# Gated convolution, causal attention and product-key expert layers with layer norms

A Trainium2 kernel in raw Bass, and a series of changes to it. Each change is traced through the code, then its result is given.

The kernel runs a gated depthwise convolution, attention and two product-key expert layers over 256 tokens held as two blocks of 128, with a layer norm after each sublayer. Projections other than the one with `conv_w_in` run on the tensor engine as three passes over high and low parts, which the scalar, vector and pool engines split off. In an expert layer the vector engine takes most of the dots with gathered rows; the rows at the `TURNED` ring positions are transposed and multiplied on the tensor engine. The first half of the expert output is summed row by row by `add`, and the second half by `weigh` through dense mixing weights in `mix`. PSUM is one tensor `ps` of eight banks, and counting semaphores such as `h_taken`, `mix_taken` and `slot_taken` order every reuse of a bank or ring buffer.

## The inputs

The reference program's inputs, by name, type and shape:

~~~text
x: float32 [1, 256, 2048]
conv_w_in: float32 [1, 2048, 4096]
conv_b_in: float32 [1, 4096]
conv_w_dw: float32 [1, 31, 1, 2048]
conv_b_dw: float32 [1, 2048]
conv_ln_g: float32 [1, 2048]
conv_ln_b: float32 [1, 2048]
conv_w_out: float32 [1, 2048, 2048]
conv_b_out: float32 [1, 2048]
attn_w_kv: float32 [2048, 4096]
attn_w_q: float32 [1, 2048, 2048]
attn_w_o: float32 [1, 2048, 2048]
peer_w_q: float32 [2, 2048, 2048]
peer_sub_keys: float32 [2, 8, 2, 128, 128]
peer_u: float32 [2, 16384, 2048]
peer_v: float32 [2, 16384, 2048]
ln_g: float32 [2, 2, 2048]
ln_b: float32 [2, 2, 2048]
~~~

## The kernel

This version passes the check below. Parts that the changes do not touch are left out, as marked.

~~~python
from contextlib import ExitStack
import concourse.bass as bass
from concourse import mybir
F32 = mybir.dt.float32
F32R = mybir.dt.float32r
U32 = mybir.dt.uint32
ALU = mybir.AluOpType
ACT = mybir.ActivationFunctionType
AX_X = mybir.AxisListType.X
P = 128
LN_EPS = 1e-5
TOPK = 16
RING = 4
U_RING = 8
TURNED = (3, 7)
G_RING = 6
D_RING = 4
BATCH = 4
FIRST_ADDS = 16
LN_STEPS = 13
LN_HEAD = 9
HEAD_STEPS = 31
PART_LOGITS = 1
PART_INDEX = 15
PART_STEPS = 18
PILOT = 4
CONV_ORDER = (0, 1, 2, 3, 4, 5, 6, 7, 9, 10, 11, 8, 13, 14, 12, 15)
CH_DIVIDED = (7, 9, 11, 13)
EARLY_HEADS = 5
def build(nc, x, conv_w_in, conv_b_in, conv_w_dw, conv_b_dw, conv_ln_g, conv_ln_b, conv_w_out, conv_b_out,
          attn_w_kv, attn_w_q, attn_w_o, peer_w_q, peer_sub_keys, peer_u, peer_v, ln_g, ln_b, out):
    _, S, D = x.shape
    KC = D // P
    TB = S // P
    W = conv_w_dw.shape[1]
    PAD = W - 1
    HEADS = D // P
    LAYERS, PH, _, NKEY, DQ = peer_sub_keys.shape
    HC = PH * 2
    NEXP = peer_u.shape[1]
    SLOTS = PH * TOPK
    GROUPS = SLOTS // U_RING
    DOTTED = [s for s in range(U_RING) if s not in TURNED]
    NT, ND = len(TURNED), len(DOTTED)
    HALF = D // 2
    TILES = TB * SLOTS
    BATCHES = P // BATCH
    ALPHA = (2.0 * LAYERS) ** 0.25
    SCALE = float(P) ** -0.5
    def head_at(h):
        return HEAD_STEPS * h + (PART_STEPS if h >= EARLY_HEADS else 0)
    def part_at(tb, half):
        n = 2 * tb + half
        return HEAD_STEPS * (PH if n else EARLY_HEADS) + PART_STEPS * n
    Q = D // 512
    PANELS = 8
    assert TB == 2 and KC == 16 and Q == 4 and NKEY == P and DQ == P and HC == KC
    P_OUT, P_WQ = 2 * PANELS, [3 * PANELS, 8 * PANELS]
    P_K, P_V, P_Q, P_O = 4 * PANELS, 5 * PANELS, 6 * PANELS, 7 * PANELS
    HALVES = 2 * PANELS
    def first_half(n):
        return 2 * (n - P_OUT)
    IN_HALVES = 2 * P_OUT
    U_OUT, U_WQ = first_half(P_OUT), [first_half(n) for n in P_WQ]
    U_K, U_V, U_Q, U_O = first_half(P_K), first_half(P_V), first_half(P_Q), first_half(P_O)
    TOKEN_MAJOR = (range(U_OUT, U_OUT + HALVES), range(U_V, U_V + HALVES), range(U_O, U_O + HALVES))
    with ExitStack() as ctx:
        def sb(name, shape, dt=F32):
            return ctx.enter_context(nc.sbuf_tensor(name, shape, dt))
        def sem(name):
            return ctx.enter_context(nc.semaphore(name))
        ps = ctx.enter_context(nc.psum_tensor("ps", [P, 8, 512], F32))
# ... lines 73 to 87 left out
        NB_IN = 2 * KC
# ... lines 89 to 121 left out
        def view(at, *shape):
            n = 1
            for d in shape:
                n *= d
            v = work[:, at:at + n]
            if len(shape) == 2:
                return v.rearrange("p (a b) -> p a b", a=shape[0])
            if len(shape) == 3:
                return v.rearrange("p (a b c) -> p a b c", a=shape[0], b=shape[1])
            return v
# ... lines 132 to 166 left out
        AW = S + P
# ... lines 168 to 218 left out
        v_tab = peer_v.rearrange("l e (c d) -> (l e c) d", c=2)
        def panel_chan(slot):
            return ring[:, slot, :].rearrange("p (c n) -> p c n", c=KC)
        def panel_tok(slot):
            return ring[:, slot, :].rearrange("p (c n) -> p c n", c=2)
        def landed(n):
            if n < P_OUT:
                return n // RING + 1
            return P_OUT // RING + (n - P_OUT) // 2 + 1
        def raw_half(u):
            slot, m = (u // 2) % 2, u % 2
            if any(u in r for r in TOKEN_MAJOR):
                return panel_tok(slot)[:, m, :]
            return panel_chan(slot)[:, :, m * P:(m + 1) * P]
        def half_as(buf, u):
            v = buf[:, u % 2, :]
            return v if any(u in r for r in TOKEN_MAJOR) else v.rearrange("p (c n) -> p c n", c=KC)
        def buffer_free(u):
            return max(IN_HALVES, IN_HALVES + u - 1)
        def u_tile(s):
            return ring[:, s // 2, (s % 2) * D:(s % 2 + 1) * D]
        def turned_banks(h):
            return ps[:, Q + 2 * h:Q + 2 * h + 2, :].rearrange("p a (b c) -> p (a b) c", c=P)
        def add_tile(k):
            if k < 4:
                return work[:, 16384 + k * HALF:16384 + (k + 1) * HALF]
            return more_add[:, k - 4, :]
        def dense_bank(tb, q):
            return Q * tb + q
        def slot_bank(tb):
            return (Q + 2) * tb
        def mix_bank(tb, b):
            return 2 * tb + b
        def add_sum(tb):
            return ps[:, Q * tb:Q * tb + Q // 2, :].rearrange("p a b -> p (a b)")
        def wait_shifted(eng, k):
            if k < KC // 2:
                eng.wait_ge(shifted, k + 1)
            elif k % 4 == 0:
                eng.wait_ge(pool_free, 1 + k // 4 + 1)
            else:
                eng.wait_ge(shifted, KC // 2 + (3 * (k // 4 - 2) + k % 4))
        block = ctx.enter_context(nc.Block())
        @block.sync
        def _(sp):
            for tb in range(TB):
                sp.dma_start(x_tok[:, tb, :], x[0, tb * P:(tb + 1) * P, :]).then_inc(x_loaded, 16)
            def by_columns(w):
                return w.rearrange("(c p) n -> p c n", p=P)
            def load_chan(w, n, col):
                sp.dma_start(panel_chan(n % RING), by_columns(w)[:, :, col:col + 256]).then_inc(panel[n % RING], 16)
            def load_rows(n):
                if n and n % 2 == 0:
                    sp.wait_ge(ln_steps[n - 1], TB * LN_STEPS)
                for i, w in enumerate((ln_g, ln_b)):
                    sp.dma_start(ln_rows[:, i, :], w[n // 2, n % 2:n % 2 + 1, :].partition_broadcast(P)) \
                      .then_inc(rows_loaded, 16)
            def load_keys(layer):
                sp.dma_start(sk_raw, peer_sub_keys[layer].rearrange("h c k d -> k (h c) d")).then_inc(sk_loaded, 16)
# ... lines 278 to 282 left out
            RT = W * KC // 4
# ... lines 284 to 290 left out
            with sp.Fori(1, 2 * PANELS // RING) as i:
                for s in range(RING):
                    sp.wait_ge(proj, 2 * RING * i + (2 * s - 2 * RING + (2 if s % 2 else 3)))
                    sp.dma_start(panel_chan(s), by_columns(w_in)[:, :, bass.ds(i * 512 + ((s % 2) * D + (s // 2) * 256), 256)]) \
                      .then_inc(panel[s], 16)
            def load_split(w, n, p, token_major=False, col=0):
                local = n - P_OUT
                if local < 2:
                    sp.wait_ge(proj, IN_HALVES - 5 + local)
                elif n >= P_K + 2 or n < P_K:
                    sp.wait_ge(w_split, 2 * (local - 1))
                if token_major:
                    to, src = panel_tok(local % 2), by_columns(w)[:, 2 * p:2 * p + 2, col:col + D]
                else:
                    to, src = panel_chan(local % 2), by_columns(w)[:, :, p * 256:p * 256 + 256]
                sp.dma_start(to, src).then_inc(panel[local % 2], 16)
# ... lines 307 to 310 left out
            def load_v(layer):
                rows = peer_v[layer]
                full = NKEY // D_RING - 1
                sp.wait_ge(ln_steps[2 * layer], TB * LN_STEPS)
                with sp.Fori(0, full) as i:
                    for k in range(D_RING):
                        sp.wait_ge(d_used, i * D_RING + (layer * NKEY + k + 1))
                        sp.dma_start(all_v[:, k, :], rows[bass.ds(i * (D_RING * P) + k * P, P), HALF:D]).then_inc(v_all[k], 16)
                sp.wait_ge(mix_taken, 2 + BATCHES * TB * (layer + 1))
                for k in range(D_RING):
                    row = full * D_RING + k
# ... lines 322 to 324 left out
                    if k >= 2:
                        sp.wait_ge(d_used, D_RING + layer * NKEY + row - 1)
                    sp.dma_start(last_v[:, k % 2, :], rows[row * P:(row + 1) * P, HALF:D]).then_inc(v_last[k % 2], 16)
            load_v(0)
            sp.wait_ge(d_used, D_RING + NKEY)
# ... lines 330 to 351 left out
        def _(pool):
# ... lines 353 to 366 left out
            STEPS = 2 * W - 1
            pool.sem_inc(pool_free, 1)
            pool.memset(pool_pad[:, 0:PAD], 0.0).then_inc(pool_steps, STEPS)
            def product(w):
                return pool.tensor_scalar(pool_prod[:, w % 3, :], pool_pad[:, w:w + S], pool_tap[:, w:w + 1], None, ALU.mult)
# ... lines 372 to 397 left out
            def split_half(u):
                pool.wait_ge(w_rounded, u + 1)
                pool.wait_ge(proj, buffer_free(u))
                pool.tensor_tensor(out=half_as(w_lo, u), in0=raw_half(u), in1=half_as(w_hi, u).bitcast(F32),
                                   op=ALU.subtract).then_inc(w_split, 1)
# ... lines 403 to 461 left out
        def _(pe):
# ... lines 463 to 476 left out
            def passes(k, u, hi, lo, cols, x_cols):
                for w, xx in ((w_hi, hi), (w_hi, lo), (w_lo, hi)):
                    yield half_as(w, u)[:, k, cols] if cols is not None else half_as(w, u), xx[:, k, x_cols]
            def multiply_chan(u, j):
                for k in range(KC):
                    for t, (w, xx) in enumerate(passes(k, u, x_hi, x_lo, slice(0, P), slice(0, S))):
                        mm = pe.matmul(ps[:, j, 0:S], w, xx, start=(k == 0 and t == 0), stop=(k == KC - 1 and t == 2))
                mm.then_inc(proj, 1)
            def split_chan(u0, taken0):
                with pe.Fori(0, HALVES // 8) as i:
                    for j in range(8):
                        pe.wait_ge(w_split, i * 8 + (u0 + j + 1))
                        pe.wait_ge(chunk_taken, i * 8 + (taken0 + j + 1))
                        multiply_chan(u0 + j, j)
            def split_tok(u0, hi, lo, ready, add):
                def multiply(k, tb):
                    for q in range(Q):
                        if k == KC - 1 and q:
                            mm.then_inc(bank_sum, 1)
                        for t, (w, xx) in enumerate(passes(k, u0 + k, hi, lo, None, slice(tb * P, (tb + 1) * P))):
                            mm = pe.matmul(ps[:, Q * tb + q, :], xx, w[:, q * 512:(q + 1) * 512],
                                           start=(not add and k == 0 and t == 0), stop=(k == KC - 1 and t == 2),
                                           skip_group_check=True)
                    return mm
# ... lines 501 to 509 left out
            def residual(tb, q):
                return pe.matmul(ps[:, Q * tb + q, :], alpha_ident[:, :], x_tok[:, tb, q * 512:(q + 1) * 512],
                                 start=True, stop=True, skip_group_check=True)
# ... lines 513 to 518 left out
            RT = W * KC // 4
# ... lines 520 to 544 left out
            def residual_bias(tb, q):
                residual(tb, q)
                pe.matmul(ps[:, Q * tb + q, :], ones[0:1, :], bias_row[0:1, q * 512:(q + 1) * 512],
                          start=False, stop=True, skip_group_check=True)
# ... lines 549 to 564 left out
            residual_bias(1, 2)
            split_tok(U_OUT, x_hi, conv_lo, lambda k: pe.wait_ge(conv_split, k + 1), True)
            def peer(layer):
                turn_x(1 + 2 * layer)
# ... lines 569 to 586 left out
                            for tb in range(TB):
                                mm = pe.matmul(ps[:, j, S + tb * P:S + (tb + 1) * P], q_now[:, j, tb * P:(tb + 1) * P],
                                               sk_t[:, bass.ds(i * 8 + j, 1), :].rearrange("p a b -> p (a b)"),
                                               start=True, stop=True)
                            mm.then_inc(score_ready, 1)
                pe.wait_ge(score_taken, 8 + HC * (layer + 1))
                def turn_slots(tb):
                    pe.wait_ge(route[layer], part_at(tb, 1) + PART_INDEX)
                    n = layer * TB + tb
                    pe.wait_ge(mix_taken, 2 + BATCHES * n)
                    for c in range(2):
                        pe.transpose(ps[:, slot_bank(tb), c * P:(c + 1) * P], row_e[:, tb, c, :], ident[:, :])
                    pe.wait_ge(coef_done, n + 1)
                    pe.transpose(ps[:, slot_bank(tb), 2 * P:3 * P], coef[:, tb, :], ident[:, :]).then_inc(slot_ready, 1)
                def mix_pair(tb, i):
                    at = (layer * TB + tb) * BATCHES
                    for b in range(2):
                        pe.wait_ge(hot_ready, i * 2 + (at + b + 1))
                        pe.wait_ge(mix_taken, i * 2 + (at + b + 1))
                        for k in range(BATCH):
                            mm = pe.matmul(ps[:, mix_bank(tb, b), k * P:(k + 1) * P], hot_2[:, b, k, :], hot_1[:, b, k, :], start=True, stop=True)
                        mm.then_inc(mix_ready, 1)
                def turn_dot_x(tb):
                    for h in range(2):
                        for c in range(KC // 2):
                            k = h * (KC // 2) + c
                            mm = pe.transpose(turned_banks(h)[:, c, :], x_tok[:, tb, k * P:(k + 1) * P], ident[:, :])
                        mm.then_inc(dot_x_turned, 1)
                    pe.wait_ge(dot_x_taken, 2 * (layer * TB + tb + 1))
                def turned_dots(tb, i):
                    base = (layer * TB + tb) * GROUPS
                    for e, s in enumerate(TURNED):
# ... lines 619 to 621 left out
                            pe.wait_ge(u_taken, i * (2 * NT) + (2 * n + h + 1))
                            for c in range(KC // 2):
                                k = h * (KC // 2) + c
                                mm = pe.transpose(turned_banks(h)[:, c, :], u_tile(s)[:, k * P:(k + 1) * P], ident[:, :])
                            mm.then_inc(u_turned, 1)
                        pe.wait_ge(h_taken, i * NT + (n + 1))
                        for h in range(2):
                            pe.wait_ge(u_taken, i * (2 * NT) + (2 * n + h + 3))
                            for c in range(KC // 2):
                                mm = pe.matmul(ps[:, 2 + e, 0:P], u_chan[:, h, c, :], x_dot[:, h * (KC // 2) + c, :],
                                               start=(h == 0 and c == 0), stop=(h == 1 and c == KC // 2 - 1), skip_group_check=True)
                            mm.then_inc(h_steps, 1)
                turn_dot_x(0)
                with pe.Fori(0, GROUPS) as i:
                    turned_dots(0, i)
                turn_dot_x(1)
                turned_dots(1, 0)
                turn_slots(0)
                turned_dots(1, 1)
                with pe.Fori(0, GROUPS - 2) as i:
                    mix_pair(0, i)
                    turned_dots(1, i + 2)
                with pe.Fori(GROUPS - 2, BATCHES // 2) as i:
                    mix_pair(0, i)
                turn_slots(1)
                for tb in range(TB):
                    for q in range(Q // 2):
                        mm = residual(tb, q)
                    mm.then_inc(x_scaled, 1)
                with pe.Fori(0, BATCHES // 2) as i:
                    mix_pair(1, i)
                pe.wait_ge(mix_taken, 2 + BATCHES * TB * (layer + 1))
                for tb in range(TB):
                    for q in range(Q // 2, Q):
                        residual(tb, q)
                def weigh(row, tile):
                    for tb in range(TB):
                        for q in range(Q // 2, Q):
                            mm = pe.matmul(ps[:, dense_bank(tb, q), :], mix[tb][:, row, :], tile[:, q * 512 - HALF:(q + 1) * 512 - HALF],
                                           start=False, stop=True, skip_group_check=True)
                    return mm
                full = NKEY // D_RING - 1
                for i in range(full):
                    for k in range(D_RING):
                        pe.wait_ge(v_all[k], (layer * full + i + 1) * 16)
                        weigh(i * D_RING + k, all_v[:, k, :]).then_inc(d_used, 1)
                for k in range(D_RING):
                    pe.wait_ge(v_last[k % 2], (2 * layer + k // 2 + 1) * 16)
                    mm = weigh(full * D_RING + k, last_v[:, k % 2, :]).then_inc(d_used, 1)
            peer(0)
            turn_x(2)
            pe.wait_ge(x_split, 16)
# ... lines 674 to 677 left out
            for t in range(-2, HEADS + 3):
# ... lines 679 to 688 left out
                if 0 <= t + 1 < HEADS:
# ... lines 690 to 693 left out
                    pe.matmul(ps[:, h % 2, 0:S], k_t[:, h, 0:P], q_t[:, h, :], start=True, stop=True)
                    pe.matmul(ps[:, h % 2, S:AW], k_t[:, h, P:S], q_t[:, h, P:S], start=True, stop=True).then_inc(z_ready, 1)
                if 0 <= t - 3:
                    h = t - 3
# ... lines 698 to 703 left out
                    pe.matmul(ps[:, b, P:S], v_tok[:, 1, h * P:(h + 1) * P], att[:, h % 5, S:AW],
                              start=False, stop=True, skip_group_check=True).then_inc(o_ready, 1)
                if 0 <= t - 1 < HEADS:
                    h = t - 1
# ... lines 708 to 713 left out
                    pe.matmul(ps[:, b, S:AW], tri[:, :], soft[:, h % 3, S:AW], start=True, stop=True,
                              skip_group_check=True).then_inc(rest_ready, 1)
            for b in range(6):
                if b == 4:
# ... lines 718 to 722 left out
        def _(act):
# ... lines 724 to 727 left out
            def take_x(n):
                for b in range(8):
                    tb, j = b // Q, b % Q
                    act.wait_ge(xt_ready, 8 * n + b + 1)
                    to = x_hi if n else x_chan
                    act.activation(to[:, 4 * j:4 * j + 4, tb * P:(tb + 1) * P],
                                   ps[:, b, :].rearrange("p (a b) -> p a b", a=4), ACT.Copy).then_inc(xt_taken, 1)
            def norm(n, tb):
                if tb == 0 or n % 2:
                    act.preload_act_table(ACT.Sqrt)
                v = lnv[:, tb, :]
                act.wait_ge(ln_steps[n], LN_STEPS * tb + 6)
                act.activation(v[:, 1:2], v[:, 0:1], ACT.Sqrt).then_inc(ln_act[n], 1)
            def round_half(u):
                if u % 2 == 0:
                    n = P_OUT + u // 2
                    act.wait_ge(panel[n % 2], 16 * landed(n))
                act.wait_ge(proj, buffer_free(u))
                act.activation(half_as(w_hi, u), raw_half(u), ACT.Copy).then_inc(w_rounded, 1)
            def exp_of(layer, tb, half):
                act.wait_ge(route[layer], part_at(tb, half) + PART_LOGITS)
                part = logits[:, half * (PH // 2):(half + 1) * (PH // 2), :]
                act.activation(part, part, ACT.Exp).then_inc(route_exp, 1)
            take_x(0)
            act.wait_ge(vec_t, 1)
            act.activation(vec[:, :], ps[:, 6, 0:NB_IN + 3 * KC], ACT.Copy).then_inc(vec_taken, 1)
            act.wait_ge(vec_t, 2)
            act.activation(taps[:, :], ps[:, 7, 0:W * KC], ACT.Copy).then_inc(vec_taken, 1)
            act.wait_ge(vec_taken, 2)
            with act.Fori(0, KC // 4) as i:
# ... lines 758 to 777 left out
            def swish(k):
                act.wait_ge(ch_steps, CH_DIVIDED[k // 4])
                act.activation(conv[:, k, :], conv[:, k, :], ACT.Silu, scale=vec[:, NB_IN + KC + k:NB_IN + KC + k + 1],
                               bias=vec[:, NB_IN + 2 * KC + k:NB_IN + 2 * KC + k + 1]).then_inc(ch_act, 1)
                act.wait_ge(ch_act, 2 * k + 2)
                act.activation(x_hi[:, k, :], conv[:, k, :], ACT.Copy).then_inc(ch_act, 1)
            for k in range(4):
                swish(k)
# ... lines 786 to 789 left out
            def peer(layer):
# ... lines 791 to 795 left out
                for j in range(4):
                    act.wait_ge(sk_ready, 4 * layer + j + 1)
                    act.activation(sk_t[:, 4 * j:4 * j + 4, :], ps[:, j, :].rearrange("p (a b) -> p a b", a=4),
                                   ACT.Copy).then_inc(sk_taken, 1)
                for c in range(0, HC, 2):
                    for m in range(c, c + 2):
                        act.wait_ge(proj, 2 * P_WQ[layer] + m + 1)
                        if m >= 8:
                            act.wait_ge(score_ready, HC * layer + m - 7)
                        act.activation(q_now[:, m % 8, :], ps[:, m % 8, 0:S], ACT.Copy).then_inc(chunk_taken, 1)
                        if m + 2 < HALVES:
                            round_half(U_WQ[layer] + m + 2)
                    for m in range(c, c + 2):
                        act.wait_ge(score_ready, HC * layer + m + 1)
                        act.activation(score[:, :, m * NKEY:(m + 1) * NKEY],
                                       ps[:, m % 8, S:2 * S].rearrange("p (t k) -> p t k", t=TB), ACT.Copy).then_inc(score_taken, 1)
                    if c == 2 * EARLY_HEADS:
                        exp_of(layer, 0, 0)
                def take_slots(tb):
                    n = layer * TB + tb
                    act.wait_ge(u_used, ND * (1 + (n + 1) * GROUPS))
                    act.wait_ge(h_taken, NT * (1 + (n + 1) * GROUPS))
                    act.activation(coef[:, tb, :], coef[:, tb, :], ACT.Gelu).then_inc(gelu_done, 1)
                    act.wait_ge(slot_ready, n + 1)
                    act.activation(by_slot[:, tb, :, :], ps[:, slot_bank(tb), 0:3 * P].rearrange("p (a b) -> p a b", a=3), ACT.Copy) \
                       .then_inc(slot_taken, 1)
                def take_mix(tb, i, b):
                    at = (layer * TB + tb) * BATCHES
                    act.wait_ge(mix_ready, i * 2 + (at + b + 1))
                    act.activation(mix[tb][:, :, bass.ds(i * (2 * BATCH) + b * BATCH, BATCH)],
                                   ps[:, mix_bank(tb, b), :].rearrange("p (k a) -> p a k", k=BATCH), ACT.Copy).then_inc(mix_taken, 1)
                def weigh_hot(tb, i, b):
                    for k in range(BATCH):
                        last = act.activation(hot_1[:, b, k, :], hot_1[:, b, k, :], ACT.Copy,
                                              scale=by_slot[:, tb, 2, bass.ds(i * (2 * BATCH) + (b * BATCH + k), 1)])
                    last.then_inc(hot_ready, 1)
                def take_dot_x(tb):
                    for h in range(2):
                        act.wait_ge(dot_x_turned, 2 * (layer * TB + tb) + h + 1)
                        act.activation(x_dot[:, h * (KC // 2):(h + 1) * (KC // 2), :], turned_banks(h), ACT.Copy).then_inc(dot_x_taken, 1)
                def take_turned(tb, i):
                    for e in range(NT):
                        n = (layer * TB + tb) * GROUPS * NT + e
                        for h in range(2):
                            act.wait_ge(u_turned, i * (2 * NT) + (2 * NT + 2 * n + h + 1))
                            act.sem_inc(act_tick, 1)
                            act.wait_ge(h_steps, i * (2 * NT) + (2 * n + h + 1))
                            act.sem_inc(act_tick, 1)
                            act.activation(u_chan[:, h, :, :], turned_banks(h), ACT.Copy).then_inc(u_taken, 1)
                take_dot_x(0)
                exp_of(layer, 0, 1)
# ... lines 847 to 855 left out
                take_slots(0)
                act.wait_ge(slot_taken, layer * TB + 1)
                take_turned(1, 1)
                made = layer * TB * 2 * BATCHES
                def weigh_pair(i):
                    for b in range(2):
                        act.wait_ge(hot_made, i * 4 + (made + 2 * b + 2))
                        weigh_hot(0, i, b)
                        if b:
                            take_mix(0, i, 0)
                    take_mix(0, i, 1)
# ... lines 867 to 871 left out
                take_slots(1)
                act.wait_ge(slot_taken, layer * TB + 2)
                made = (layer * TB + 1) * 2 * BATCHES
                with act.Fori(0, BATCHES // 2) as i:
# ... lines 876 to 887 left out
            for u in range(U_K + 2, U_Q + 2):
                round_half(u)
                c = u - 2
                if c < U_V:
                    act.wait_ge(proj, IN_HALVES + c + 1)
                    act.activation(k_t[:, c - U_K, :], ps[:, c % 8, 0:S], ACT.Copy).then_inc(chunk_taken, 1)
                elif c == U_Q - 1:
                    act.wait_ge(first_sum, 2)
                    for b in range(8):
                        if b == Q:
                            act.wait_ge(proj, 2 * P_Q)
                        act.activation(v_tok[:, b // Q, (b % Q) * 512:(b % Q + 1) * 512], ps[:, b, :], ACT.Copy).then_inc(v_taken, 1)
            act.preload_act_table_set("natural_log_exp_and_others")
            for t in range(-1, HEADS + 3):
# ... lines 902 to 931 left out
        def _(dve):
# ... lines 933 to 939 left out
            STEPS = W + 1
            def convolve(first, last):
                with dve.Fori(first, last) as i:
                    def gated(b, to):
                        dve.wait_ge(sig_ready, i * 4 + (b + 1))
                        dve.scalar_tensor_tensor(out=to, in0=ps[:, b, 0:S], scalar=vec[:, bass.ds(i * 4 + b, 1)],
                                                 in1=sig[:, b % 2, :], op0=ALU.add, op1=ALU.mult).then_inc(glu_done, 1)
# ... lines 947 to 951 left out
                    for b in range(1, 4):
# ... lines 953 to 960 left out
                        dve.tensor_scalar(acc_c[:, e, :], hpad[:, e, 0:S], tap_c[:, e, 0:1],
                                          vec[:, bass.ds(i * 4 + (NB_IN + b), 1)], ALU.mult, ALU.add).then_inc(conv_steps, 1)
                        for w in range(1, W):
                            dve.wait_ge(conv_steps, i * (3 * STEPS) + (at + 1 + w))
                            to = acc_c[:, e, :] if w < W - 1 else conv[:, bass.ds(i * 4 + b, 1), :].rearrange("p a b -> p (a b)")
                            dve.scalar_tensor_tensor(out=to, in0=hpad[:, e, w:w + S], scalar=tap_c[:, e, w:w + 1],
                                                     in1=acc_c[:, e, :], op0=ALU.mult, op1=ALU.add).then_inc(conv_steps, 1)
                        if first:
                            dve.wait_ge(conv_steps, i * (3 * STEPS) + (at + STEPS))
# ... lines 970 to 983 left out
            dve.wait_ge(ch_steps, 2)
            dve.tensor_tensor(out=ch_msq, in0=ch_mean, in1=ch_mean, op=ALU.mult).then_inc(ch_steps, 1)
            dve.wait_ge(ch_steps, 3)
            dve.wait_ge(ch_stat, 3)
            dve.scalar_tensor_tensor(out=ch_rstd[:, 0, :], in0=ps[:, 6, 0:S], scalar=LN_EPS, in1=ch_msq,
                                     op0=ALU.add, op1=ALU.subtract).then_inc(ch_steps, 1)
            def centre(q):
                c = conv[:, 4 * q:4 * q + 4, :]
                dve.tensor_tensor(out=c, in0=c, in1=ch_mean.unsqueeze(1).to_broadcast([P, 4, S]), op=ALU.subtract).then_inc(ch_steps, 1)
            def divide(q):
                dve.wait_ge(ch_steps, CH_DIVIDED[q] - 1)
                c = conv[:, 4 * q:4 * q + 4, :]
                dve.tensor_tensor(out=c, in0=c, in1=ch_rstd[:, 0:1, :].to_broadcast([P, 4, S]), op=ALU.mult).then_inc(ch_steps, 1)
            dve.wait_ge(shifted, KC - 2)
            dve.wait_ge(squared, KC)
# ... lines 999 to 1002 left out
            def conv_low(k):
                dve.wait_ge(ch_act, 2 * k + 3)
                dve.tensor_tensor(out=conv_lo[:, k, :], in0=conv[:, k, :], in1=x_hi[:, k, :].bitcast(F32),
                                  op=ALU.subtract).then_inc(conv_split, 1)
            def split_half(u):
                dve.wait_ge(w_rounded, u + 1)
                dve.wait_ge(proj, buffer_free(u))
                dve.tensor_tensor(out=half_as(w_lo, u), in0=raw_half(u), in1=half_as(w_hi, u).bitcast(F32),
                                  op=ALU.subtract).then_inc(w_split, 1)
# ... lines 1012 to 1016 left out
            for q in range(2, 4):
                centre(q)
                divide(q)
            dve.wait_ge(w_split, U_OUT + 2)
            for u in range(2, HALVES):
                split_half(U_OUT + u)
                if u + 2 < KC:
                    conv_low(u + 2)
            def norm(n, tb, wait_bank):
                at = LN_STEPS * tb
                for q in range(Q):
                    wait_bank(q)
                    dve.bn_stats(stats[:, tb, q, :], ps[:, Q * tb + q, :]).then_inc(ln_steps[n], 1)
                dve.wait_ge(ln_steps[n], at + 4)
                dve.bn_aggr(mv[:, tb, :], stats[:, tb, :, :]).then_inc(ln_steps[n], 1)
                dve.wait_ge(ln_steps[n], at + 5)
                dve.tensor_scalar(lnv[:, tb, 0:1], mv[:, tb, 1:2], LN_EPS, None, ALU.add).then_inc(ln_steps[n], 1)
                dve.wait_ge(rows_loaded, 32 * (n + 1))
                for c in range(2):
                    cols = slice(c * HALF, (c + 1) * HALF)
                    of = ps[:, Q * tb + 2 * c:Q * tb + 2 * c + 2, :].rearrange("p a b -> p (a b)")
                    dve.scalar_tensor_tensor(out=x_tok[:, tb, cols], in0=of, scalar=mv[:, tb, 0:1], in1=ln_rows[:, 0, cols],
                                             op0=ALU.subtract, op1=ALU.mult).then_inc(ln_steps[n], 1)
                dve.wait_ge(ln_act[n], tb + 1)
                dve.reciprocal(lnv[:, tb, 2:3], lnv[:, tb, 1:2]).then_inc(ln_steps[n], 1)
                dve.wait_ge(ln_steps[n], at + LN_HEAD)
                for q in range(Q):
                    cols = slice(q * 512, (q + 1) * 512)
                    dve.scalar_tensor_tensor(out=x_tok[:, tb, cols], in0=x_tok[:, tb, cols], scalar=lnv[:, tb, 2:3],
                                             in1=ln_rows[:, 1, cols], op0=ALU.mult, op1=ALU.add).then_inc(ln_steps[n], 1)
            def top16(values, indices, table, rows, at, done):
                for r in range(rows):
# ... lines 1049 to 1074 left out
            def route_part(layer, tb, half):
                done = route[layer]
                at = part_at(tb, half)
                HH, HS = PH // 2, SLOTS // 2
# ... lines 1079 to 1082 left out
                flat_j = best_j[:, tb, heads, :].rearrange("p h k -> p (h k)")
                dve.tensor_scalar(row_j[:, 0, slots], flat_j, 4, None, ALU.logical_shift_right).then_inc(done, 1)
                dve.tensor_scalar(row_j[:, 1, slots], flat_j, TOPK - 1, None, ALU.bitwise_and).then_inc(done, 1)
                dve.wait_ge(done, at + 3)
                dve.tensor_copy(row_f[:, 0, slots], row_j[:, 0, slots]).then_inc(done, 1)
# ... lines 1088 to 1094 left out
                for c in range(2):
# ... lines 1096 to 1098 left out
                    dve.tensor_tensor(out=hot_hk, in0=hot_hk, in1=keys[:, :, c, :].unsqueeze(2).to_broadcast([P, HH, TOPK, TOPK]),
                                      op=ALU.mult).then_inc(done, 1)
                    dve.wait_ge(done, at + 8 + 3 * c)
                    dve.tensor_reduce(row_e[:, tb, c, slots], hot_s, AX_X, ALU.add).then_inc(done, 1)
                    dve.wait_ge(done, at + 9 + 3 * c)
                dve.scalar_tensor_tensor(out=row_f[:, 0, slots], in0=row_e[:, tb, 0, slots], scalar=float(NKEY), in1=row_e[:, tb, 1, slots],
                                         op0=ALU.mult, op1=ALU.add).then_inc(done, 1)
                dve.wait_ge(done, at + 13)
                dve.tensor_scalar(index[:, tb, slots], row_f[:, 0, slots], float(layer * NEXP), None, ALU.add).then_inc(done, 1)
                dve.tensor_scalar(index_v[:, tb, slots], row_f[:, 0, slots], 2.0, float(2 * layer * NEXP), ALU.mult, ALU.add).then_inc(done, 1)
                dve.wait_ge(route_exp, 2 * TB * layer + 2 * tb + half + 1)
                dve.tensor_reduce(gsum[:, 0, heads], logits[:, heads, :], AX_X, ALU.add).then_inc(done, 1)
# ... lines 1111 to 1113 left out
                dve.tensor_tensor(out=gate[:, tb, slots].rearrange("p (h k) -> p h k", k=TOPK), in0=logits[:, heads, :],
                                  in1=gsum[:, 1, heads].unsqueeze(2).to_broadcast([P, HH, TOPK]), op=ALU.mult).then_inc(done, 1)
                dve.wait_ge(done, at + 18)
            def x_low(n):
                for b in range(8):
                    tb, j = b // Q, b % Q
                    dve.wait_ge(xt_taken, 8 * n + b + 1)
                    part = (slice(None), slice(4 * j, 4 * j + 4), slice(tb * P, (tb + 1) * P))
                    dve.tensor_tensor(out=x_lo[part], in0=ps[:, b, :].rearrange("p (a b) -> p a b", a=4),
                                      in1=x_hi[part].bitcast(F32), op=ALU.subtract).then_inc(x_split, 1)
            def peer(layer):
                def sublayer_sum(tb, q):
                    if q < Q - 1:
                        dve.wait_ge(bank_sum, ((Q - 1) * TB) * 2 * layer + (Q - 1) * tb + q + 1)
                    elif tb == 0:
                        dve.wait_ge(first_sum, 2 * layer + 1)
                    else:
                        dve.wait_ge(proj, 2 * P_WQ[layer])
                def mixer_sum(tb, q):
                    if q == 0:
                        dve.wait_ge(g_used, G_RING + (layer + 1) * TILES - 1 + tb)
                    if q == Q // 2:
                        dve.wait_ge(d_used, D_RING + (layer + 1) * NKEY)
                for tb in range(TB):
                    norm(2 * layer, tb, lambda q: sublayer_sum(tb, q))
                x_low(1 + 2 * layer)
                def dot(tb, s, landed_at, slot):
                    dve.wait_ge(u_row[s], landed_at)
                    dve.scalar_tensor_tensor(out=u_tile(s), in0=u_tile(s), scalar=1.0, in1=x_tok[:, tb, :],
                                             op0=ALU.mult, op1=ALU.mult, accum_out=coef[:, tb, slot]).then_inc(u_used, 1)
                def take_dot(tb, e, steps, slot):
                    dve.wait_ge(h_steps, steps)
                    block = ps[:, 2 + e, 0:P]
                    dve.scalar_tensor_tensor(out=block, in0=block, scalar=1.0, in1=ident[:, :],
                                             op0=ALU.mult, op1=ALU.mult, accum_out=coef[:, tb, slot]).then_inc(h_taken, 1)
                def dots(tb, first, last):
                    base = (layer * TB + tb) * GROUPS
                    with dve.Fori(first, last) as i:
                        for s in range(U_RING):
                            if s in TURNED:
                                e = TURNED.index(s)
                                take_dot(tb, e, i * (2 * NT) + (2 * ((base - 1) * NT + e) + 4), bass.ds(i * U_RING + s - U_RING, 1))
                            else:
                                dot(tb, s, i * 16 + (base + 1) * 16, bass.ds(i * U_RING + s, 1))
                def last_dot(tb, e):
                    s = TURNED[e]
                    take_dot(tb, e, 2 * (((layer * TB + tb + 1) * GROUPS - 1) * NT + e) + 4, slice(SLOTS - U_RING + s, SLOTS - U_RING + s + 1))
                def opening_dots(tb, first, last):
                    for s in range(first, last):
                        if s not in TURNED:
                            dot(tb, s, ((layer * TB + tb) * GROUPS + 1) * 16, slice(s, s + 1))
                        elif tb:
                            last_dot(tb - 1, TURNED.index(s))
                def weights(tb):
                    dve.wait_ge(gelu_done, layer * TB + tb + 1)
                    dve.tensor_tensor(out=coef[:, tb, :], in0=coef[:, tb, :], in1=gate[:, tb, :], op=ALU.mult).then_inc(coef_done, 1)
                def add(k, tb, n, slot):
                    dve.wait_ge(g_row[k], n[0])
                    dve.wait_ge(g_used, n[1])
                    dve.scalar_tensor_tensor(out=add_sum(tb), in0=add_tile(k), scalar=coef[:, tb, slot], in1=add_sum(tb),
                                             op0=ALU.mult, op1=ALU.add).then_inc(g_used, 1)
                def masks(tb, b):
                    if layer or tb or b:
                        dve.wait_ge(mix_ready, (layer * TB + tb) * BATCHES + b - 1)
                    for c, hot_c in enumerate((hot_1, hot_2)):
                        dve.tensor_tensor(out=hot_c[:, b % 2, :, :], in0=iota_f[:, :].unsqueeze(1).to_broadcast([P, BATCH, P]),
                                          in1=by_slot[:, tb, c, b * BATCH:(b + 1) * BATCH].unsqueeze(2).to_broadcast([P, BATCH, P]),
                                          op=ALU.is_equal).then_inc(hot_made, 1)
                for h in range(PH):
# ... lines 1183 to 1195 left out
                dots(1, 1, 2)
                dve.wait_ge(slot_taken, layer * TB + 1)
                for b in range(BATCHES):
                    masks(0, b)
                    if b < 28 and b % 2:
                        dots(1, 2 + b // 2, 3 + b // 2)
                for e in range(NT):
                    last_dot(1, e)
                weights(1)
                uses = [-(-(TILES - k) // G_RING) for k in range(G_RING)]
                dve.wait_ge(slot_taken, layer * TB + 2)
                dve.wait_ge(x_scaled, (layer + 1) * TB)
                for b in range(BATCHES):
                    masks(1, b)
                    if b % 2:
                        n = b // 2
                        add(n % G_RING, n % TB, ((layer * uses[n % G_RING] + n // G_RING + 1) * 16, G_RING + layer * TILES + n - 1),
                            slice(n // TB, n // TB + 1))
                with dve.Fori(0, (TILES - FIRST_ADDS) // G_RING) as i:
# ... lines 1215 to 1227 left out
            for t in range(-1, HEADS + 3):
# ... lines 1229 to 1235 left out
                if 0 <= t < HEADS:
# ... lines 1237 to 1241 left out
                    dve.scalar_tensor_tensor(out=soft[:, h % 3, :], in0=z, scalar=-1.0, in1=z,
                                             op0=ALU.mult, op1=ALU.max).then_inc(z_abs, 1)
                if 0 <= t - 1 < HEADS:
                    h = t - 1
# ... lines 1246 to 1251 left out
                    dve.tensor_tensor(out=diagonal, in0=diagonal, in1=causal[:, :].unsqueeze(1).to_broadcast([P, 2, P]),
                                      op=ALU.mult).then_inc(z_soft, 1)
                if 0 <= t - 2 < HEADS:
                    h = t - 2
                    dve.wait_ge(att_exp, h + 1)
                    diagonal = att[:, h % 5, :].rearrange("p (a b) -> p a b", b=P)[:, 0:3:2, :]
                    dve.scalar_tensor_tensor(out=diagonal, in0=diagonal, scalar=1.0,
                                             in1=causal[:, :].unsqueeze(1).to_broadcast([P, 2, P]),
                                             op0=ALU.min, op1=ALU.mult).then_inc(att_masked, 1)
                if 0 <= t - 3:
                    h = t - 3
# ... lines 1263 to 1268 left out
_INS = ["x", "conv_w_in", "conv_b_in", "conv_w_dw", "conv_b_dw", "conv_ln_g", "conv_ln_b", "conv_w_out", "conv_b_out",
        "attn_w_kv", "attn_w_q", "attn_w_o", "peer_w_q", "peer_sub_keys", "peer_u", "peer_v", "ln_g", "ln_b"]
def kernel(**inputs):
# ... lines 1272 to 1276 left out
    for name in _INS:
        a = np.ascontiguousarray(inputs[name])
        arrays[f"in_{name}"] = a
        args.append(nc.dram_tensor(f"in_{name}", a.shape, mybir.dt.from_np(a.dtype), kind="ExternalInput").ap())
    out = nc.dram_tensor("out_dram", inputs["x"].shape, F32, kind="ExternalOutput").ap()
# ... lines 1282 to 1285 left out
~~~

## The check

Each version is built for the chip and then run in the instruction-level simulator with its race detector on. The run must end, and the outputs must be finite and agree with the reference within bounds. A version can fail by a data race (a PSUM bank conflict among them), a semaphore race, a deadlock, NaN or inf, wrong values, a read of memory that it has not written, or a refusal by the build. The simulator fills memory that was never written with NaN and refuses most reads of bytes that still belong to an earlier tile.

## Change 1, to the kernel above

~~~diff
--- before.py
+++ after.py
@@ -595,16 +595,16 @@
                     n = layer * TB + tb
                     pe.wait_ge(mix_taken, 2 + BATCHES * n)
                     for c in range(2):
-                        pe.transpose(ps[:, slot_bank(tb), c * P:(c + 1) * P], row_e[:, tb, c, :], ident[:, :])
+                        pe.transpose(ps[:, 0, c * P:(c + 1) * P], row_e[:, tb, c, :], ident[:, :])
                     pe.wait_ge(coef_done, n + 1)
-                    pe.transpose(ps[:, slot_bank(tb), 2 * P:3 * P], coef[:, tb, :], ident[:, :]).then_inc(slot_ready, 1)
+                    pe.transpose(ps[:, 0, 2 * P:3 * P], coef[:, tb, :], ident[:, :]).then_inc(slot_ready, 1)
                 def mix_pair(tb, i):
                     at = (layer * TB + tb) * BATCHES
                     for b in range(2):
                         pe.wait_ge(hot_ready, i * 2 + (at + b + 1))
                         pe.wait_ge(mix_taken, i * 2 + (at + b + 1))
                         for k in range(BATCH):
-                            mm = pe.matmul(ps[:, mix_bank(tb, b), k * P:(k + 1) * P], hot_2[:, b, k, :], hot_1[:, b, k, :], start=True, stop=True)
+                            mm = pe.matmul(ps[:, b, k * P:(k + 1) * P], hot_2[:, b, k, :], hot_1[:, b, k, :], start=True, stop=True)
                         mm.then_inc(mix_ready, 1)
                 def turn_dot_x(tb):
                     for h in range(2):
@@ -644,16 +644,12 @@
                 with pe.Fori(GROUPS - 2, BATCHES // 2) as i:
                     mix_pair(0, i)
                 turn_slots(1)
-                for tb in range(TB):
-                    for q in range(Q // 2):
-                        mm = residual(tb, q)
-                    mm.then_inc(x_scaled, 1)
                 with pe.Fori(0, BATCHES // 2) as i:
                     mix_pair(1, i)
-                pe.wait_ge(mix_taken, 2 + BATCHES * TB * (layer + 1))
                 for tb in range(TB):
                     for q in range(Q // 2, Q):
-                        residual(tb, q)
+                        pe.matmul(ps[:, dense_bank(tb, q), :], alpha_ident[:, :], x_tok[:, tb, q * 512:(q + 1) * 512],
+                                  start=True, stop=True, skip_group_check=True)
                 def weigh(row, tile):
                     for tb in range(TB):
                         for q in range(Q // 2, Q):
@@ -661,6 +657,7 @@
                                            start=False, stop=True, skip_group_check=True)
                     return mm
                 full = NKEY // D_RING - 1
+                pe.wait_ge(mix_taken, 2 + BATCHES * TB * (layer + 1))
                 for i in range(full):
                     for k in range(D_RING):
                         pe.wait_ge(v_all[k], (layer * full + i + 1) * 16)
@@ -817,13 +814,13 @@
                     act.wait_ge(h_taken, NT * (1 + (n + 1) * GROUPS))
                     act.activation(coef[:, tb, :], coef[:, tb, :], ACT.Gelu).then_inc(gelu_done, 1)
                     act.wait_ge(slot_ready, n + 1)
-                    act.activation(by_slot[:, tb, :, :], ps[:, slot_bank(tb), 0:3 * P].rearrange("p (a b) -> p a b", a=3), ACT.Copy) \
+                    act.activation(by_slot[:, tb, :, :], ps[:, 0, 0:3 * P].rearrange("p (a b) -> p a b", a=3), ACT.Copy) \
                        .then_inc(slot_taken, 1)
                 def take_mix(tb, i, b):
                     at = (layer * TB + tb) * BATCHES
                     act.wait_ge(mix_ready, i * 2 + (at + b + 1))
                     act.activation(mix[tb][:, :, bass.ds(i * (2 * BATCH) + b * BATCH, BATCH)],
-                                   ps[:, mix_bank(tb, b), :].rearrange("p (k a) -> p a k", k=BATCH), ACT.Copy).then_inc(mix_taken, 1)
+                                   ps[:, b, :].rearrange("p (k a) -> p a k", k=BATCH), ACT.Copy).then_inc(mix_taken, 1)
                 def weigh_hot(tb, i, b):
                     for k in range(BATCH):
                         last = act.activation(hot_1[:, b, k, :], hot_1[:, b, k, :], ACT.Copy,
@@ -1023,10 +1020,17 @@
                 if u + 2 < KC:
                     conv_low(u + 2)
             def norm(n, tb, wait_bank):
+                mixed = n % 2 == 0
+                def sums(q):
+                    if mixed:
+                        return ps[:, Q * tb + q, :]
+                    if q < Q // 2:
+                        return x_tok[:, tb, q * 512:(q + 1) * 512]
+                    return ps[:, dense_bank(tb, q), :]
                 at = LN_STEPS * tb
                 for q in range(Q):
                     wait_bank(q)
-                    dve.bn_stats(stats[:, tb, q, :], ps[:, Q * tb + q, :]).then_inc(ln_steps[n], 1)
+                    dve.bn_stats(stats[:, tb, q, :], sums(q)).then_inc(ln_steps[n], 1)
                 dve.wait_ge(ln_steps[n], at + 4)
                 dve.bn_aggr(mv[:, tb, :], stats[:, tb, :, :]).then_inc(ln_steps[n], 1)
                 dve.wait_ge(ln_steps[n], at + 5)
@@ -1034,7 +1038,12 @@
                 dve.wait_ge(rows_loaded, 32 * (n + 1))
                 for c in range(2):
                     cols = slice(c * HALF, (c + 1) * HALF)
-                    of = ps[:, Q * tb + 2 * c:Q * tb + 2 * c + 2, :].rearrange("p a b -> p (a b)")
+                    if mixed:
+                        of = ps[:, Q * tb + 2 * c:Q * tb + 2 * c + 2, :].rearrange("p a b -> p (a b)")
+                    elif c == 0:
+                        of = x_tok[:, tb, cols]
+                    else:
+                        of = ps[:, dense_bank(tb, 2):dense_bank(tb, 2) + 2, :].rearrange("p a b -> p (a b)")
                     dve.scalar_tensor_tensor(out=x_tok[:, tb, cols], in0=of, scalar=mv[:, tb, 0:1], in1=ln_rows[:, 0, cols],
                                              op0=ALU.subtract, op1=ALU.mult).then_inc(ln_steps[n], 1)
                 dve.wait_ge(ln_act[n], tb + 1)
@@ -1170,7 +1179,7 @@
                 def add(k, tb, n, slot):
                     dve.wait_ge(g_row[k], n[0])
                     dve.wait_ge(g_used, n[1])
-                    dve.scalar_tensor_tensor(out=add_sum(tb), in0=add_tile(k), scalar=coef[:, tb, slot], in1=add_sum(tb),
+                    dve.scalar_tensor_tensor(out=x_tok[:, tb, 0:HALF], in0=add_tile(k), scalar=coef[:, tb, slot], in1=x_tok[:, tb, 0:HALF],
                                              op0=ALU.mult, op1=ALU.add).then_inc(g_used, 1)
                 def masks(tb, b):
                     if layer or tb or b:
@@ -1202,6 +1211,8 @@
                 for e in range(NT):
                     last_dot(1, e)
                 weights(1)
+                for tb in range(TB):
+                    dve.tensor_scalar(x_tok[:, tb, 0:HALF], x_tok[:, tb, 0:HALF], ALPHA, None, ALU.mult).then_inc(x_scaled, 1)
                 uses = [-(-(TILES - k) // G_RING) for k in range(G_RING)]
                 dve.wait_ge(slot_taken, layer * TB + 2)
                 dve.wait_ge(x_scaled, (layer + 1) * TB)
~~~

The change accumulates the first half of the expert sum in `x_tok`, scaled by `ALPHA` on the vector engine, and moves slot transposes and mix products to banks 0 and 1. Two things are to be checked: whether every read of unscaled `x_tok[:, tb, 0:HALF]` precedes the scaling, and whether `turn_slots` and `mix_pair` overwrite those banks only after their contents are copied.

`dot` reads `x_tok[:, tb, :]` on the vector engine and `turn_dot_x` transposes it on the tensor engine, then waits for `dot_x_taken`. The scaling follows `weights(1)`, which waits for `gelu_done` at layer * TB + 2. The Gelu behind that count waits for `u_used` and `h_taken` through all 16 groups of block 1, and those takes need matmuls issued after `turn_dot_x(1)`. The remaining residuals read only q = 2 and 3, columns from 1024. So no unscaled read is left. Two `x_scaled` increments a layer meet the wait for (layer + 1) * TB ahead of the adds.

`turn_slots(1)` waits for `mix_taken` at 2 + 32 * n, which covers all 32 products of block 0, before it overwrites bank 0. `mix_pair(1, 0)` needs `hot_ready`, which `weigh_hot` posts after the scalar engine's wait for `slot_taken` at layer * TB + 2, so the slot copy is complete. For product m, `mix_taken` at m + 1, less the leading 2, covers product m - 2 of the same bank. `weigh` starts behind the full `mix_taken` count. The second-half residuals no longer wait for that count, but they open banks 2, 3, 6 and 7, which no product uses now. They follow `mix_pair(1, i)`, whose `hot_ready` comes after block 1's wait for every `h_taken`, so the dots in banks 2 and 3 are taken, and the `u_taken` waits of `turned_dots` cover the copies out of banks 6 and 7.

Verdict: it passes the check.

Result: the version passed the check.

## Change 2, on top of change 1

~~~diff
--- before.py
+++ after.py
@@ -244,13 +244,7 @@
                 return work[:, 16384 + k * HALF:16384 + (k + 1) * HALF]
             return more_add[:, k - 4, :]
         def dense_bank(tb, q):
-            return Q * tb + q
-        def slot_bank(tb):
-            return (Q + 2) * tb
-        def mix_bank(tb, b):
-            return 2 * tb + b
-        def add_sum(tb):
-            return ps[:, Q * tb:Q * tb + Q // 2, :].rearrange("p a b -> p (a b)")
+            return Q + (Q // 2) * tb + q - Q // 2
         def wait_shifted(eng, k):
             if k < KC // 2:
                 eng.wait_ge(shifted, k + 1)
@@ -593,11 +587,12 @@
                 def turn_slots(tb):
                     pe.wait_ge(route[layer], part_at(tb, 1) + PART_INDEX)
                     n = layer * TB + tb
-                    pe.wait_ge(mix_taken, 2 + BATCHES * n)
+                    if n:
+                        pe.wait_ge(slot_taken, n)
                     for c in range(2):
-                        pe.transpose(ps[:, 0, c * P:(c + 1) * P], row_e[:, tb, c, :], ident[:, :])
+                        pe.transpose(ps[:, 2, c * P:(c + 1) * P], row_e[:, tb, c, :], ident[:, :])
                     pe.wait_ge(coef_done, n + 1)
-                    pe.transpose(ps[:, 0, 2 * P:3 * P], coef[:, tb, :], ident[:, :]).then_inc(slot_ready, 1)
+                    pe.transpose(ps[:, 2, 2 * P:3 * P], coef[:, tb, :], ident[:, :]).then_inc(slot_ready, 1)
                 def mix_pair(tb, i):
                     at = (layer * TB + tb) * BATCHES
                     for b in range(2):
@@ -628,7 +623,7 @@
                         for h in range(2):
                             pe.wait_ge(u_taken, i * (2 * NT) + (2 * n + h + 3))
                             for c in range(KC // 2):
-                                mm = pe.matmul(ps[:, 2 + e, 0:P], u_chan[:, h, c, :], x_dot[:, h * (KC // 2) + c, :],
+                                mm = pe.matmul(ps[:, 3, e * P:(e + 1) * P], u_chan[:, h, c, :], x_dot[:, h * (KC // 2) + c, :],
                                                start=(h == 0 and c == 0), stop=(h == 1 and c == KC // 2 - 1), skip_group_check=True)
                             mm.then_inc(h_steps, 1)
                 turn_dot_x(0)
@@ -814,7 +809,7 @@
                     act.wait_ge(h_taken, NT * (1 + (n + 1) * GROUPS))
                     act.activation(coef[:, tb, :], coef[:, tb, :], ACT.Gelu).then_inc(gelu_done, 1)
                     act.wait_ge(slot_ready, n + 1)
-                    act.activation(by_slot[:, tb, :, :], ps[:, 0, 0:3 * P].rearrange("p (a b) -> p a b", a=3), ACT.Copy) \
+                    act.activation(by_slot[:, tb, :, :], ps[:, 2, 0:3 * P].rearrange("p (a b) -> p a b", a=3), ACT.Copy) \
                        .then_inc(slot_taken, 1)
                 def take_mix(tb, i, b):
                     at = (layer * TB + tb) * BATCHES
@@ -1152,7 +1147,7 @@
                                              op0=ALU.mult, op1=ALU.mult, accum_out=coef[:, tb, slot]).then_inc(u_used, 1)
                 def take_dot(tb, e, steps, slot):
                     dve.wait_ge(h_steps, steps)
-                    block = ps[:, 2 + e, 0:P]
+                    block = ps[:, 3, e * P:(e + 1) * P]
                     dve.scalar_tensor_tensor(out=block, in0=block, scalar=1.0, in1=ident[:, :],
                                              op0=ALU.mult, op1=ALU.mult, accum_out=coef[:, tb, slot]).then_inc(h_taken, 1)
                 def dots(tb, first, last):
~~~

The change moves the dense sums to banks 4 to 7, slot transposes to bank 2 and both turned dots to bank 3, and replaces a wait in `turn_slots`. Two things are to be checked: whether bank 3 keeps each dot intact until `take_dot` reads it, and whether `slot_taken` suffices to order each reuse of bank 2.

`turned_dots` writes bank 3, columns 0 to 127 for e = 0 and 128 to 255 for e = 1, and `take_dot` reads the matching block behind `h_steps`. The wait before the matmuls is unchanged: dot m, in issue order, asks for `h_taken` at m + 1. The count `NT * (1 + (n + 1) * GROUPS)` in `take_slots` shows two increments ahead of the takes, so dot m - 1 need not be taken. The tensor engine posts the first dot of a group and goes on to write the second into columns 128 to 255, while the vector engine can still be reading columns 0 to 127. The PSUM page of the Trainium skill states that two engines in one bank and quadrant collide even on disjoint columns.

In the mixing phase the products use banks 0 and 1, the dense sums 4 to 7 and the dots 3, so bank 2 holds slot transposes only. `slot_taken` at n counts one finished copy per earlier call, and each layer's first call follows the `score_taken` wait. Bank 2 is ordered; bank 3 carries a data race.

Verdict: it fails with a data race.

Result: the version failed with a data race.

~~~text
PsumBankConflict: PSUM bank conflict (core 0): DVE READ(ps) and the earlier PE WRITE(ps) both use PSUM bank 3, partitions 0-31, and nothing orders them: the earlier instruction is PE instruction #1905 and engine DVE is only synchronized with PE instructions through #1881. Two engines may not access one 2048-byte PSUM bank within the same 32-partition quadrant at the same time, reads included and whether or not their bytes overlap (here partitions 0-127 on PE and 0-127 on DVE): the bank is one single-ported RAM per partition and the hardware does not arbitrate. On trn2 the NEFF runs to completion and NRT reports TRAINIUM_NC_ERROR_TYPE_PSUM_COLLISION (NRT_EXEC_COMPLETED_WITH_ERR, code 1004), a colliding read can return corrupted data and a colliding Activation or DVE write is mostly dropped; measured for every pairing of a PE write, an Activation read or write and a DVE read or write in one block, clean across quadrants and across banks. Order the two with a semaphore wait, or put them on different banks. (neuron-cc's scheduler fences such pairs, in a pass concourse does not run; Tile serializes the accesses to each PSUM bank.)
[cut]
~~~

## Change 3, on top of change 1

~~~diff
--- before.py
+++ after.py
@@ -244,13 +244,7 @@
                 return work[:, 16384 + k * HALF:16384 + (k + 1) * HALF]
             return more_add[:, k - 4, :]
         def dense_bank(tb, q):
-            return Q * tb + q
-        def slot_bank(tb):
-            return (Q + 2) * tb
-        def mix_bank(tb, b):
-            return 2 * tb + b
-        def add_sum(tb):
-            return ps[:, Q * tb:Q * tb + Q // 2, :].rearrange("p a b -> p (a b)")
+            return Q + (Q // 2) * tb + q - Q // 2
         def wait_shifted(eng, k):
             if k < KC // 2:
                 eng.wait_ge(shifted, k + 1)
~~~

The change maps `dense_bank` onto banks 4 to 7 and deletes the helpers `slot_bank`, `mix_bank` and `add_sum`. Two things are to be checked: whether the copies out of `turned_banks` are complete before the tensor engine opens the dense sums in those banks, and whether the kernel no longer calls any of the deleted helpers.

Every call of `dense_bank` has q = 2 or 3, so 4 + 2 * tb + q - 2 gives banks 4 and 5 for block 0, 6 and 7 for block 1. `turned_banks(h)` covers the same pairs, 4 and 5 for h = 0, 6 and 7 for h = 1. Before the transposes of half h of dot n, in issue order, the tensor engine waits for `u_taken` at 2 * n + h + 1, and before its matmuls at 2 * n + h + 3. Two more is one dot of two copies, so that half has itself been copied out. The last dot of block 1, in `turned_dots(1, 15)`, precedes the residuals that open the dense sums. The two waits before its matmuls leave no copy from banks 4 to 7 outstanding. `weigh` and `norm` also take their bank from `dense_bank`, and `mixer_sum` waits for `d_used` over all 128 rows before the read.

In the version it starts from, `turn_slots` and `take_slots` name bank 0, `mix_pair` and `take_mix` name bank `b`, and `add` sums into `x_tok[:, tb, 0:HALF]`. The three deleted names stand in no other printed line, so no printed call is left unresolved.

Verdict: it passes the check.

Result: the version passed the check.
